# A change to a kernel

A Trainium2 kernel in Tile for eight cores. Each change is traced through the code before it is run; then its result is given, and at the end why.

## The inputs

From the reference program:

~~~python
D_MODEL = 1024
BATCH = 1
SEQ = 2048
DEPTH = 1
D_LRU = D_MODEL // 2
D_CM = D_MODEL - D_LRU
D_MIX = D_LRU + D_CM
LRU_HEADS = 8
LRU_HEAD_DIM = D_LRU // LRU_HEADS
CM_GROUPS = 8
CONV_SHORT = 4
CONV_LONG = 31
LRU_C = 8.0
D_FF = ((8 * D_MODEL + 3 * 256 - 1) // (3 * 256)) * 256
D_IN = 2 * D_LRU + 2 * D_CM
EPS = 1e-6
kernel_name = "hymba_style_rglru_conformer_hybrid"
_drawn_inputs = setup_float32
def setup_float32(seed: int = 0) -> dict:
    key = jax.random.key(0)
    ks = jax.random.split(key, 24)
    f32 = jnp.float32
    def nrm(k, shape, fan_in, scale=1.0):
        return jax.random.normal(k, shape, f32) * (scale * fan_in ** -0.5)
    def gain(k, shape):
        return 1.0 + 0.05 * jax.random.normal(k, shape, f32)
    def bias(k, shape):
        return 0.02 * jax.random.normal(k, shape, f32)
    u = jax.random.uniform(ks[9], (DEPTH, D_LRU), f32, 0.9, 0.999)
    a0 = u ** (1.0 / LRU_C)
    lru_lambda = jnp.log(a0) - jnp.log1p(-a0)
    return {
        "x": jax.random.normal(ks[0], (BATCH, SEQ, D_MODEL), f32),
        "norm_mix": gain(ks[1], (DEPTH, D_MODEL)),
        "w_in": nrm(ks[2], (DEPTH, D_MODEL, D_IN), D_MODEL),
        "conv4_w": nrm(ks[3], (DEPTH, CONV_SHORT, D_LRU), CONV_SHORT),
        "conv4_b": bias(ks[4], (DEPTH, D_LRU)),
        "gate_a_w": nrm(ks[5], (DEPTH, LRU_HEADS, LRU_HEAD_DIM, LRU_HEAD_DIM), LRU_HEAD_DIM),
        "gate_a_b": bias(ks[6], (DEPTH, D_LRU)),
        "gate_x_w": nrm(ks[7], (DEPTH, LRU_HEADS, LRU_HEAD_DIM, LRU_HEAD_DIM), LRU_HEAD_DIM),
        "gate_x_b": bias(ks[8], (DEPTH, D_LRU)),
        "lru_lambda": lru_lambda,
        "dw31_w": nrm(ks[10], (DEPTH, CONV_LONG, D_CM), CONV_LONG),
        "dw31_b": bias(ks[11], (DEPTH, D_CM)),
        "cm_ln_g": gain(ks[12], (DEPTH, D_CM)),
        "cm_ln_b": bias(ks[13], (DEPTH, D_CM)),
        "out_norm_lru": gain(ks[14], (DEPTH, D_LRU)),
        "out_norm_cm": gain(ks[15], (DEPTH, D_CM)),
        "w_out": nrm(ks[16], (DEPTH, D_MIX, D_MODEL), D_MIX, 0.5),
        "norm_ffn": gain(ks[17], (DEPTH, D_MODEL)),
        "w_gate": nrm(ks[18], (DEPTH, D_MODEL, D_FF), D_MODEL),
        "w_up": nrm(ks[19], (DEPTH, D_MODEL, D_FF), D_MODEL),
        "w_down": nrm(ks[20], (DEPTH, D_FF, D_MODEL), D_FF, 0.5),
        "norm_final": gain(ks[21], (D_MODEL,)),
    }
def setup_float32(seed=0):
    import zlib
    import numpy as np
    out = dict(_drawn_inputs(seed))
    spreads = {}
    factors = {'gate_a_b': 8.0,
     'gate_x_b': 8.0,
     'dw31_b': 4.316,
     'cm_ln_g': 2.988,
     'cm_ln_b': 8.0,
     'out_norm_lru': 4.092,
     'out_norm_cm': 3.473,
     'norm_ffn': 3.088}
    for name, (base, spread) in spreads.items():
        noise = np.random.default_rng([zlib.crc32(name.encode()), seed]).standard_normal(out[name].shape)
        drawn = base * np.exp(spread * noise) if base else spread * noise
        out[name] = __import__('jax').numpy.asarray(drawn.astype(out[name].dtype))
    for name, factor in factors.items():
        out[name] = (out[name] * factor).astype(out[name].dtype)
    return out
def setup_inputs():
    return {k: jnp.asarray(v).astype(jnp.bfloat16) for k, v in setup_float32(0).items()}
~~~

## The kernel

This version passes the check below. Lines that stand in the diff are not repeated here, as marked.

~~~python
import math
from contextlib import ExitStack
import numpy as np
import concourse.bass as bass
import concourse.tile as tile
from concourse import mybir
from concourse.libnrt import PhysicalAddress, get_dma_mask_from_physical
from concourse.masks import make_identity
# ... lines 9 to 14 stand in the diff
GROUPS = [list(range(8))]
S = 2048
D = 1024
T = 256
H = 30
W = T + H
# ... lines 21 to 27 stand in the diff
def kernel(tc, ins, outs):
    nc = tc.nc
    out = outs[0]
    x = ins["x"]
    pe, dve, act, pool_e, sp = nc.tensor, nc.vector, nc.scalar, nc.gpsimd, nc.sync
    es = ExitStack()
    with es:
        es.enter_context(nc.allow_non_contiguous_dma(reason="small parameter columns"))
        keep = es.enter_context(tc.tile_pool(name="keep", bufs=1))
        ps = es.enter_context(tc.tile_pool(name="ps", bufs=8, space=bass.MemoryType.PSUM))
# ... lines 38 to 79 stand in the diff
            masks[r, 8:16] = masks[r, :8]
            masks[r, 8] = 0.0
            masks[r, 16:24] = [0.0] + [1.0] * 7
            masks[r, 24] = 1.0 if r else 0.0
        mtab = nc.inline_tensor(masks, name="core_masks")
# ... lines 85 to 183 stand in the diff
        dve.tensor_scalar(dd[:], wv[:], 1.0, 1e-30, OP.subtract, OP.max)
        dve.tensor_tensor(lw[:], lw[:], ee[:], OP.mult)
        dve.reciprocal(dd[:], dd[:])
        dve.tensor_tensor(lw[:], lw[:], dd[:], OP.mult)
# ... lines 188 to 214 stand in the diff
            if j % 2 == 0:
# ... lines 216 to 243 stand in the diff
        def conv4(jj):
            b = bank()
            for j2 in range(2):
# ... lines 247 to 260 stand in the diff
                act.activation(t1[:, j, :], ba[:, sl], ACT.Tanh, scale=0.5, bias=gab[:, j : j + 1], accum_out=s1[:, j : j + 1])
                act.activation(t2[:, j, :], bx[:, sl], ACT.Tanh, scale=0.5, bias=gxb[:, j : j + 1])
            for j2 in range(2):
# ... lines 264 to 272 stand in the diff
            act.activation(bb[:, s2], bb[:, s2], ACT.Sqrt, scale=-0.25)
            dve.tensor_tensor(bb[:, s2], bb[:, s2], ic[:, s2], OP.mult)
            for j in range(jj * 2, jj * 2 + 2):
# ... lines 276 to 294 stand in the diff
            pe.transpose(b[:8, :128], pay[:], identf[:])
# ... lines 296 to 321 stand in the diff
        dve.tensor_tensor(fa[:], fa[:], mbc(16), OP.add)
# ... lines 323 to 391 stand in the diff
        wu2 = late.tile([128, 8, FF - F1 * 128], BF, name="wu2")
        for b2 in range((NF - F1) // 2):
            sl = slice(b2 * 256, (b2 + 1) * 256)
            gsl = slice(F1 * 128 + b2 * 256, F1 * 128 + (b2 + 1) * 256)
            sp.dma_start(out=wg2[:, :, sl], in_=w_g[:, :, gsl])
            sp.dma_start(out=wu2[:, :, sl], in_=w_u[:, :, gsl])
        wd = late.tile([128, NF, D], BF, name="wd")
# ... lines 399 to 416 stand in the diff
        x2gt = late.tile([128, D], F32, name="x2gt")
        sc2 = late.tile([128, 512], BF, name="sc2")
        sf = late.tile([128, 4], F32, name="sf")
        rf = late.tile([128, 2], F32, name="rf")
        outv = out[0].rearrange("(r t p) d -> p t r d", r=8, t=2)
        with tc.collective(replica_groups=GROUPS, shared_outs=[recv[:]], sems=2) as cc:
            for t in range(2):
                for dh in range(2):
                    sl = slice(dh * 512, dh * 512 + 512)
                    b = bank()
                    for f in range(NF):
                        pe.matmul(b[:], fT[:, f, t * 128 : t * 128 + 128], wd[:, f, sl], start=(f == 0), stop=(f == NF - 1))
                    dve.tensor_tensor(x2t[:, sl], b[:], x1[:, t, sl], OP.add)
# ... lines 430 to 438 stand in the diff
                        if t == 0:
                            cc.wait_entry_barrier(synchronizes=[recv[:]])
                        cc.wait_inc(cc.sems[t], total_incs(arm), acquire=[recv[:, t]])
                        sp.dma_start(out=outv[:, t, 0, :], in_=o[:, t, :])
                        sp.dma_start(out=outv[:, t, 1:8, :], in_=recv[:, t])
                    else:
                        dst, mask = route(arm, arm.logical - rank)
                        cc.remote_dma(recv[:, t, rank - 1, :], o[:, t, :], remote_sem=cc.sems[t], pid=dst.pnc, routing_id=dst.rid, dma_engine_mask=mask)
def route(arm, target_logical):
    dst = PhysicalAddress.from_phys(logical_to_physical_core_id(target_logical, arm.node_id_4), node_id=arm.node_id_4)
    return dst, get_dma_mask_from_physical(arm.pa.phys, dst.phys)
def total_incs(arm):
    base = arm.logical - arm.logical % 8
    dst = logical_to_physical_core_id(base, arm.node_id_4)
    return sum(bin(get_dma_mask_from_physical(logical_to_physical_core_id(base + r, arm.node_id_4), dst)).count("1") for r in range(1, 8))
~~~

## The check

Each version is built for the chip and then run in the instruction-level simulator with its race detector on. The run must end, and the outputs must be finite and agree with the reference within bounds. A version can fail by a data race, a semaphore race, a deadlock, NaN or inf, wrong values, a read of memory that it has not written, or a refusal by the build. The simulator fills memory that was never written with NaN and refuses most reads of bytes that still belong to an earlier tile. Tile gives a tile its slot at its first write; tiles of one tag take their slots in the order in which the code first writes them, while other ready work may be reordered; a deadlock over slots is found when the kernel is built. The race detector takes semaphore waits and drains, with what follows from them, as order. Queue order serves between TensorE's matmuls and transposes, except in the row-tile case below; on another engine it does not order a compute instruction's write after an earlier compute instruction's read, whatever the distance. It also counts as data races, when nothing orders them, two engines on one PSUM bank and 32-partition quadrant, reads included; two matmuls from different row tiles of one tiling mode into one bank and quadrant; and two Pool instructions in which different Q7 cores both read or both write the same 16 partitions, the cores being counted from each operand's start partition. A wait on an engine's compute instruction covers its earlier compute instructions. Most reads of SBUF or PSUM bytes last written under another tensor's name are refused, padding included.

## Change 1, to the kernel above

~~~diff
--- before.py
+++ after.py
@@ -9,6 +9,7 @@
 from concourse.replica_groups import logical_to_physical_core_id
 BF = mybir.dt.bfloat16
 F32 = mybir.dt.float32
+I32 = mybir.dt.int32
 ACT = mybir.ActivationFunctionType
 OP = mybir.AluOpType
 ET = mybir.EngineType
@@ -21,7 +22,8 @@
 WP = 288
 FF = 2816
 NF = FF // 128
-F1 = 12
+F1 = 14
+FA = 6
 EPS = 1e-6
 def input_shard_spec():
     return {}
@@ -38,42 +40,57 @@
         dram = es.enter_context(tc.tile_pool(name="dram", bufs=1, space=bass.MemoryType.DRAM))
         def bank(name="bank"):
             return ps.tile([128, 512], F32, name=name, tag="b")
-        pid = sp.partition_id()
+        es.enter_context(tc.manual_schedule(engines={ET.PE, ET.Activation, ET.DVE, ET.Pool, ET.SP}))
         xt = keep.tile([128, 2, D], BF, name="xt")
         wg1 = keep.tile([128, 8, F1 * 128], BF, name="wg1")
         wu1 = keep.tile([128, 8, F1 * 128], BF, name="wu1")
-        x1 = keep.tile([128, 2, D], F32, name="x1")
+        x1 = keep.tile([128, 2, D], BF, name="x1")
         ident = keep.tile([128, 128], BF, name="ident")
         gfin = keep.tile([128, D], BF, name="gfin")
-        nffn = keep.tile([128, 8], F32, name="nffn")
+        h2 = keep.tile([128, 8, T], BF, name="h2")
+        pc2 = keep.tile([128, 28], F32, name="pc2")
+        nffn = pc2[:, 20:28]
         mix = tc.tile_pool(name="mix", bufs=1)
         mx = mix.__enter__()
         win = mx.tile([128, 8, 2048], BF, name="win")
+        xh = mx.tile([H, D], BF, name="xh")
+        hT = mx.tile([128, 8, W], BF, name="hT")
+        scr = mx.tile([128, D], BF, name="scr")
+        scr2 = mx.tile([128, D], BF, name="scr2")
+        L = mx.tile([8, 16, 4, 32], BF, name="L")
+        d4 = mx.tile([128, 4, 4, 128], BF, name="d4")
+        xl = mx.tile([128, 4, T + 3], BF, name="xl")
+        cT = mx.tile([128, 4, T], BF, name="cT")
+        G = mx.tile([128, 4, WP], BF, name="G")
+        tg = mx.tile([128, 2, W], BF, name="tg")
+        t1 = mx.tile([128, 4, T], F32, name="t1")
+        t2 = mx.tile([128, 4, T], BF, name="t2")
+        th = mx.tile([128, 4, T], BF, name="th")
+        aa = mx.tile([128, 4, T], F32, name="aa")
+        R = mx.tile([128, 16, 284], BF, name="R")
+        W4 = mx.tile([128, 16, 8, 32], BF, name="W4")
         wout = mx.tile([128, 8, D], BF, name="wout")
-        xh = mx.tile([H, D], BF, name="xh")
+        pid = sp.partition_id()
         for t in range(2):
             sp.dma_start(out=xt[:, t, :], in_=x[0, bass.ds(pid * T + t * 128, 128), :])
         sp.dma_start(out=xh[:], in_=x[0, bass.ds(((pid + 7) % 8) * T + (T - H), H), :])
         w_in = ins["w_in"][0].rearrange("(k p) c -> p k c", p=128)
         for lo, hi in ((0, 256), (256, 512), (1024, 1280), (1536, 1792), (1280, 1536), (1792, 2048), (512, 1024)):
             sp.dma_start(out=win[:, :, lo:hi], in_=w_in[:, :, lo:hi])
-        sp.dma_start(out=wout[:], in_=ins["w_out"][0].rearrange("(k p) c -> p k c", p=128))
         w_g = ins["w_gate"][0].rearrange("(k p) c -> p k c", p=128)
         w_u = ins["w_up"][0].rearrange("(k p) c -> p k c", p=128)
-        for b in range(F1 // 2):
+        w_o = ins["w_out"][0].rearrange("(k p) c -> p k c", p=128)
+        def ffn_load(b):
             sl = slice(b * 256, (b + 1) * 256)
             sp.dma_start(out=wg1[:, :, sl], in_=w_g[:, :, sl])
             sp.dma_start(out=wu1[:, :, sl], in_=w_u[:, :, sl])
-        make_identity(nc, ident[:])
-        epsc = keep.tile([128, 1], F32, name="epsc")
-        pool_e.memset(epsc[:], EPS)
-        def column(key, n, view):
-            raw = mx.tile([128, n], BF, name="raw_" + key)
-            pool_e.dma_start(out=raw[:], in_=view)
-            return raw
-        def vec(key):
-            return column(key, 4, ins[key][0].rearrange("(j p) -> p j", p=128))
-        nmix_r = column("norm_mix", 8, ins["norm_mix"][0].rearrange("(k p) -> p k", p=128))
+        ffn_load(0)
+        PT1 = mx.tile([40, 128], BF, name="PT1")
+        PT2 = mx.tile([28, 128], BF, name="PT2")
+        act.dma_start(out=PT1[0:8], in_=ins["norm_mix"][0].rearrange("(k p) -> k p", p=128))
+        act.dma_start(out=PT1[8:24], in_=ins["conv4_w"][0].rearrange("k (j p) -> (k j) p", p=128))
+        for i, key in enumerate(("conv4_b", "gate_a_b", "gate_x_b", "lru_lambda")):
+            act.dma_start(out=PT1[24 + 4 * i : 28 + 4 * i], in_=ins[key][0].rearrange("(j p) -> j p", p=128))
         masks = np.zeros((8, 25), np.float32)
         for r in range(8):
             masks[r, :8] = [1.0 if s < r else 0.0 for s in range(8)]
@@ -85,99 +102,91 @@
         msk = mx.tile([128, 25], F32, name="msk")
         gpid = pool_e.partition_id()
         pool_e.dma_start(out=msk[:], in_=mtab[bass.ds(gpid, 1), :].to_broadcast([128, 25]))
-        c4_r = mx.tile([128, 4, 4], BF, name="c4_r")
-        for k in range(4):
-            pool_e.dma_start(out=c4_r[:, k, :], in_=ins["conv4_w"][0, k].rearrange("(j p) -> p j", p=128))
-        c4b_r = vec("conv4_b")
+        make_identity(nc, ident[:])
         gw = mx.tile([128, 2, 4, 128], BF, name="gw")
-        pool_e.memset(gw[:], 0.0)
+        dve.memset(gw[:], 0.0)
+        dve.memset(L[:], 0.0)
+        dw = ins["dw31_w"][0]
+        for sh in range(4):
+            n = 7 if sh == 3 else 8
+            pool_e.dma_start(out=L[0:n, :, sh, :], in_=dw[sh : sh + 4 * (n - 1) + 1 : 4].rearrange("g (a c) -> g a c", c=32))
         for gi, key in enumerate(("gate_a_w", "gate_x_w")):
             gv = ins[key][0].rearrange("(j h) i o -> h i j o", h=2)
             for h in range(2):
                 pool_e.dma_start(out=gw[64 * h : 64 * h + 64, gi, :, 64 * h : 64 * h + 64], in_=gv[h])
-        lam_r = vec("lru_lambda")
-        gab_r = vec("gate_a_b")
-        gxb_r = vec("gate_x_b")
-        L = mx.tile([8, 16, 4, 32], BF, name="L")
-        pool_e.memset(L[:], 0.0)
-        dw = ins["dw31_w"][0]
-        for sh in range(4):
-            n = 7 if sh == 3 else 8
-            pool_e.dma_start(out=L[0:n, :, sh, :], in_=dw[sh : sh + 4 * (n - 1) + 1 : 4].rearrange("g (a c) -> g a c", c=32))
-        d31b_r = vec("dw31_b")
-        lng_r = vec("cm_ln_g")
-        lnb_r = vec("cm_ln_b")
-        onl_r = vec("out_norm_lru")
-        onc_r = vec("out_norm_cm")
-        nffn_r = column("norm_ffn", 8, ins["norm_ffn"][0].rearrange("(k p) -> p k", p=128))
-        pool_e.dma_start(out=gfin[:], in_=ins["norm_final"][:].partition_broadcast(128))
         identf = mx.tile([128, 128], F32, name="identf")
         make_identity(nc, identf[:])
+        for i, key in enumerate(("dw31_b", "cm_ln_g", "cm_ln_b", "out_norm_lru", "out_norm_cm")):
+            pool_e.dma_start(out=PT2[4 * i : 4 * i + 4], in_=ins[key][0].rearrange("(j p) -> j p", p=128))
+        pool_e.dma_start(out=PT2[20:28], in_=ins["norm_ffn"][0].rearrange("(k p) -> k p", p=128))
         ones_m = mx.tile([128, 128], BF, name="ones_m")
-        pool_e.memset(ones_m[:], 1.0 / 512)
-        ones1 = mx.tile([128, 1], BF, name="ones1")
-        pool_e.memset(ones1[:], 1.0)
-        hT = mx.tile([128, 8, W], BF, name="hT")
-        nmix = mx.tile([128, 8], F32, name="nmix")
-        dve.tensor_copy(nmix[:], nmix_r[:])
-        scr = mx.tile([128, D], BF, name="scr")
+        dve.memset(ones_m[:], 1.0 / 512)
+        ones_f = mx.tile([128, 128], BF, name="ones_f")
+        dve.memset(ones_f[:], 1.0)
+        ones1 = ones_f[:, 0:1]
+        warm = mx.tile([128, 512], BF, name="warm")
+        dve.memset(warm[:], 0.0)
         ss = mx.tile([128, 3], F32, name="ss")
-        scr2 = mx.tile([128, D], BF, name="scr2")
-        def rsqrt(r, ssq, npart=128, n=D):
-            act.activation(r, ssq, ACT.Sqrt, scale=1.0 / n, bias=epsc[:npart])
-            dve.reciprocal(r, r)
-        def rstd_diag(dst, ssq, n, npart, extra=None):
-            r = mx.tile([128, 1], F32, name="rs_" + dst.tensor.name)
-            rsqrt(r[:npart], ssq, npart)
-            if extra is not None:
-                pool_e.tensor_tensor(r[:npart], r[:npart], extra, OP.mult)
-            dve.tensor_scalar(dst, ident[:npart, :npart], r[:npart], None, OP.mult)
-        dg = [mx.tile([128, 128], BF, name=f"dg{t}") for t in range(2)]
+        dve.memset(ss[:], 1.0)
+        dve.memset(G[:, :, W:], 0.0)
+        def rsqrt(pool, ssq, n, w, name, npart=128):
+            v = pool.tile([128, w], F32, name=name + "_v")[:npart]
+            y = pool.tile([128, w], F32, name=name + "_y")[:npart]
+            q = pool.tile([128, w], F32, name=name + "_q")[:npart]
+            dve.tensor_scalar(v, ssq, 1.0 / n, EPS, OP.mult, OP.add)
+            dve.tensor_scalar(q.bitcast(I32), v.bitcast(I32), 1, None, OP.logical_shift_right)
+            dve.tensor_scalar(y.bitcast(I32), q.bitcast(I32), -1, 0x5F3759DF, OP.mult, OP.add)
+            for _ in range(3):
+                dve.tensor_tensor(q, y, y, OP.mult)
+                dve.tensor_tensor(q, q, v, OP.mult)
+                dve.tensor_scalar(q, q, -0.5, 1.5, OP.mult, OP.add)
+                dve.tensor_tensor(y, y, q, OP.mult)
+            return y
+        b = bank()
+        for i in range(10):
+            pe.matmul(b[:], warm[:, 0:128], warm[:], start=True, stop=True)
+        act.activation(scr[:], xt[:, 0, :], ACT.Square, accum_out=ss[:, 0:1])
+        dve.scalar_tensor_tensor(scr2[:], xt[:, 1, :], 1.0, xt[:, 1, :], OP.mult, OP.mult, accum_out=ss[:, 1:2])
+        act.activation(scr[:H], xh[:], ACT.Square, accum_out=ss[:H, 2:3])
+        b = bank()
+        pe.matmul(b[:, :40], PT1[:], ident[:40, :40], start=True, stop=True)
+        pc1 = mx.tile([128, 40], F32, name="pc1")
+        dve.tensor_copy(pc1[:], b[:, :40])
+        nmix, c4, c4b, gabx, lam = pc1[:, 0:8], pc1[:, 8:24], pc1[:, 24:28], pc1[:, 28:36], pc1[:, 36:40]
+        rx = rsqrt(mx, ss[:], D, 3, "rx")
+        dve.tensor_tensor(rx[:, 2:3], rx[:, 2:3], msk[:, 24:25], OP.mult)
+        dg = mx.tile([128, 2, 128], BF, name="dg")
         dgh = mx.tile([H, H], BF, name="dgh")
-        act.activation(scr[:], xt[:, 0, :], ACT.Square, accum_out=ss[:, 0:1])
-        rstd_diag(dg[0][:], ss[:, 0:1], D, 128)
-        dve.scalar_tensor_tensor(scr2[:], xt[:, 1, :], 1.0, xt[:, 1, :], OP.mult, OP.mult, accum_out=ss[:, 1:2])
-        rstd_diag(dg[1][:], ss[:, 1:2], D, 128)
-        act.activation(scr[:H], xh[:], ACT.Square, accum_out=ss[:H, 2:3])
-        rstd_diag(dgh[:], ss[:H, 2:3], D, H, extra=msk[:H, 24:25])
-        def nmix_bc(n):
-            return nmix[:].unsqueeze(2).to_broadcast([128, 8, n])
-        for t in range(2):
-            for kh in range(2):
+        for t in range(2):
+            dve.tensor_scalar(dg[:, t], ident[:], rx[:, t : t + 1], None, OP.mult)
+        dve.tensor_scalar(dgh[:], ident[:H, :H], rx[:H, 2:3], None, OP.mult)
+        for kh in range(2):
+            for t in range(2):
                 b = bank()
                 for k4 in range(4):
                     k = kh * 4 + k4
-                    pe.matmul(b[:, k4 * 128 : k4 * 128 + 128], xt[:, t, k * 128 : k * 128 + 128], dg[t][:], start=True, stop=True)
-                o = hT[:, kh * 4 : kh * 4 + 4, H + t * 128 : H + t * 128 + 128]
-                dve.tensor_tensor(o, b[:].rearrange("p (k n) -> p k n", k=4), nmix[:, kh * 4 : kh * 4 + 4].unsqueeze(2).to_broadcast([128, 4, 128]), OP.mult)
-        b = bank()
-        for k in range(8):
-            pe.matmul(b[:, k * H : k * H + H], xh[:, k * 128 : k * 128 + 128], dgh[:], start=True, stop=True)
-        dve.tensor_tensor(hT[:, :, 0:H], b[:, : 8 * H].rearrange("p (k n) -> p k n", k=8), nmix[:].unsqueeze(2).to_broadcast([128, 8, H]), OP.mult)
-        def f32col(raw, name, scale=None):
-            o = mx.tile(list(raw.shape), F32, name=name)
-            if scale is None:
-                dve.tensor_copy(o[:], raw[:])
-            else:
-                dve.tensor_scalar(o[:], raw[:], scale, None, OP.mult)
-            return o
-        c4 = f32col(c4_r, "c4")
-        c4b = f32col(c4b_r, "c4b")
-        gab = f32col(gab_r, "gab", 0.5)
-        gxb = f32col(gxb_r, "gxb", 0.5)
-        d31b = f32col(d31b_r, "d31b")
-        lng = f32col(lng_r, "lng")
-        lnb = f32col(lnb_r, "lnb")
-        dve.tensor_copy(nffn[:], nffn_r[:])
-        lam = f32col(lam_r, "lam")
-        nl = mx.tile([128, 4], F32, name="nl")
-        ee = mx.tile([128, 4], F32, name="ee")
-        wv = mx.tile([128, 4], F32, name="wv")
-        lw = mx.tile([128, 4], F32, name="lw")
-        dd = mx.tile([128, 4], F32, name="dd")
-        nsp4 = mx.tile([128, 4], F32, name="nsp4")
-        dve.tensor_scalar(nl[:], lam[:], -1.0, None, OP.mult)
-        dve.tensor_tensor(nl[:], nl[:], lam[:], OP.min)
+                    pe.matmul(b[:, k4 * 128 : k4 * 128 + 128], xt[:, t, k * 128 : k * 128 + 128], dg[:, t], start=True, stop=True)
+                if t == 0:
+                    o = hT[:, kh * 4 : kh * 4 + 4, H + t * 128 : H + t * 128 + 128]
+                    dve.tensor_tensor(o, b[:].rearrange("p (k n) -> p k n", k=4), nmix[:, kh * 4 : kh * 4 + 4].unsqueeze(2).to_broadcast([128, 4, 128]), OP.mult)
+                else:
+                    for k4 in range(4):
+                        k = kh * 4 + k4
+                        act.activation(hT[:, k, H + t * 128 : H + t * 128 + 128], b[:, k4 * 128 : k4 * 128 + 128], ACT.Identity, scale=nmix[:, k : k + 1])
+            if kh == 0:
+                b = bank()
+                for k in range(8):
+                    pe.matmul(b[:, k * H : k * H + H], xh[:, k * 128 : k * 128 + 128], dgh[:], start=True, stop=True)
+                dve.tensor_tensor(hT[:, :, 0:H], b[:, : 8 * H].rearrange("p (k n) -> p k n", k=8), nmix.unsqueeze(2).to_broadcast([128, 8, H]), OP.mult)
+        hb = mx.tile([128, 8], F32, name="hb")
+        dve.tensor_scalar(hb[:], gabx, 0.5, None, OP.mult)
+        gab, gxb = hb[:, 0:4], hb[:, 4:8]
+        for k in range(4):
+            for j in range(4):
+                dve.tensor_scalar(d4[:, k, j, :], ident[:], c4[:, 4 * k + j : 4 * k + j + 1], None, OP.mult)
+        nl, ee, wv, lw, dd, nsp4 = (mx.tile([128, 4], F32, name=n) for n in ("nl", "ee", "wv", "lw", "dd", "nsp4"))
+        dve.tensor_scalar(nl[:], lam, -1.0, None, OP.mult)
+        dve.tensor_tensor(nl[:], nl[:], lam, OP.min)
         act.activation(ee[:], nl[:], ACT.Exp)
         dve.tensor_scalar(wv[:], ee[:], 1.0, None, OP.add)
         act.activation(lw[:], wv[:], ACT.Ln)
@@ -188,27 +197,12 @@
         dve.tensor_scalar(dd[:], ee[:], -0.5, 1.0, OP.mult, OP.add)
         dve.tensor_tensor(dd[:], dd[:], ee[:], OP.mult)
         dve.tensor_tensor(lw[:], lw[:], dd[:], OP.max)
-        dve.tensor_scalar(dd[:], lam[:], -1.0, 0.0, OP.mult, OP.max)
+        dve.tensor_scalar(dd[:], lam, -1.0, 0.0, OP.mult, OP.max)
         dve.tensor_tensor(lw[:], lw[:], dd[:], OP.add)
         dve.tensor_scalar(nsp4[:], lw[:], -4.0, None, OP.mult)
-        d4 = mx.tile([128, 4, 4, 128], BF, name="d4")
-        for k in range(4):
-            for j in range(4):
-                dve.tensor_scalar(d4[:, k, j, :], ident[:], c4[:, k, j : j + 1], None, OP.mult)
-        b = bank()
-        for jq in range(16):
-            pe.matmul(b[:, jq * 8 : jq * 8 + 8], L[:, jq].rearrange("g s c -> g (s c)"), ident[:8, :8], start=True, stop=True)
-        w31 = mx.tile([128, 16, 8], F32, name="w31")
-        dve.tensor_scalar(w31[:], b[:, :128].rearrange("p (a g) -> p a g", a=16), 0.5, None, OP.mult)
-        mk32 = mx.tile([128, 32], F32, name="mk32")
-        dve.tensor_reduce(mk32[:], identf[:].rearrange("p (s c) -> p c s", s=4), mybir.AxisListType.X, OP.add)
-        W4 = mx.tile([128, 16, 8, 32], BF, name="W4")
-        for jq in range(16):
-            pool_e.tensor_tensor(W4[:, jq], mk32[:].unsqueeze(1).to_broadcast([128, 8, 32]), w31[:, jq].unsqueeze(2).to_broadcast([128, 8, 32]), OP.mult)
         def inproj(b, n, col, off):
             for k in range(8):
                 pe.matmul(b[:, :n], win[:, k, col : col + 128], hT[:, k, off : off + n], start=(k == 0), stop=(k == 7))
-        xl = mx.tile([128, 4, T + 3], BF, name="xl")
         for j in range(4):
             b = bank()
             inproj(b, T + 3, j * 128, H - 3)
@@ -216,28 +210,22 @@
                 act.activation(xl[:, j], b[:, : T + 3], ACT.Identity)
             else:
                 dve.tensor_copy(xl[:, j], b[:, : T + 3])
-        G = mx.tile([128, 4, WP], BF, name="G")
-        dve.memset(G[:, :, W:], 0.0)
         gd = dram.tile([512, WP], BF, name="gd")
-        R = mx.tile([128, 16, 284], BF, name="R")
         gdv = gd[:].rearrange("(a c) u -> c a u", c=32)
-        tg = mx.tile([128, 2, W], BF, name="tg")
-        def vg(j):
+        def vg_pe(j):
             bv = bank()
             inproj(bv, W, 1024 + j * 128, 0)
             bg = bank()
             inproj(bg, W, 1536 + j * 128, 0)
+            return bv, bg
+        def vg_out(j, bb2):
+            bv, bg = bb2
             act.activation(tg[:, j % 2], bg[:, :W], ACT.Tanh, scale=0.5)
             dve.scalar_tensor_tensor(G[:, j, :W], tg[:, j % 2], 1.0, bv[:, :W], OP.add, OP.mult)
         def bounce(j0, j1):
-            pool_e.dma_start(out=gd[j0 * 128 : j1 * 128, :].rearrange("(j p) u -> p j u", p=128), in_=G[:, j0:j1, :])
+            sp.dma_start(out=gd[j0 * 128 : j1 * 128, :].rearrange("(j p) u -> p j u", p=128), in_=G[:, j0:j1, :])
             for s in range(4):
-                pool_e.dma_start(out=R[32 * s : 32 * s + 32, 4 * j0 : 4 * j1, :], in_=gdv[:, 4 * j0 : 4 * j1, s : s + 284])
-        cT = mx.tile([128, 4, T], BF, name="cT")
-        t1 = mx.tile([128, 4, T], F32, name="t1")
-        t2 = mx.tile([128, 4, T], F32, name="t2")
-        aa = mx.tile([128, 4, T], F32, name="aa")
-        th = mx.tile([128, 4, T], F32, name="th")
+                (sp if s < 2 else pool_e).dma_start(out=R[32 * s : 32 * s + 32, 4 * j0 : 4 * j1, :], in_=gdv[:, 4 * j0 : 4 * j1, s : s + 284])
         bb, ic, hl = th, t2, t1
         s1 = mx.tile([128, 4], F32, name="s1")
         pay = mx.tile([128, 8], F32, name="pay")
@@ -247,14 +235,17 @@
                 j = jj * 2 + j2
                 for k in range(4):
                     pe.matmul(b[:, j2 * T : j2 * T + T], d4[:, k, j, :], xl[:, j, k : k + T], start=(k == 0), stop=(k == 3))
-                act.activation(cT[:, j, :], b[:, j2 * T : j2 * T + T], ACT.Identity, bias=c4b[:, j : j + 1])
-        def gates(jj):
+                dve.tensor_scalar(cT[:, j, :], b[:, j2 * T : j2 * T + T], c4b[:, j : j + 1], None, OP.add)
+        def gates_pe(jj):
             ba, bx = bank(), bank()
             for j2 in range(2):
                 j = jj * 2 + j2
                 sl = slice(j2 * T, j2 * T + T)
                 pe.matmul(ba[:, sl], gw[:, 0, j, :], cT[:, j, :], start=True, stop=True)
                 pe.matmul(bx[:, sl], gw[:, 1, j, :], cT[:, j, :], start=True, stop=True)
+            return ba, bx
+        def gates_out(jj, bs):
+            ba, bx = bs
             for j2 in range(2):
                 j = jj * 2 + j2
                 sl = slice(j2 * T, j2 * T + T)
@@ -264,9 +255,10 @@
                 j = jj * 2 + j2
                 act.activation(aa[:, j, :], t1[:, j, :], ACT.Exp, scale=nsp4[:, j : j + 1], bias=nsp4[:, j : j + 1])
                 act.activation(th[:, j, :], t1[:, j, :], ACT.Tanh, scale=nsp4[:, j : j + 1], bias=nsp4[:, j : j + 1])
+        def gates_mul(jj):
             s2 = slice(jj * 2, jj * 2 + 2)
             dve.scalar_tensor_tensor(ic[:, s2], t2[:, s2], 1.0, cT[:, s2], OP.add, OP.mult)
-            act.activation(t1[:, s2], aa[:, s2], ACT.Square)
+            dve.tensor_tensor(t1[:, s2], aa[:, s2], aa[:, s2], OP.mult)
             dve.scalar_tensor_tensor(bb[:, s2], t1[:, s2], 1.0, th[:, s2], OP.add, OP.mult)
         def scan_local(jj):
             s2 = slice(jj * 2, jj * 2 + 2)
@@ -276,19 +268,52 @@
                 dve.tensor_tensor_scan(hl[:, j, :], aa[:, j, :], bb[:, j, :], 0.0, OP.mult, OP.add)
             dve.tensor_copy(pay[:, 4 + jj * 2 : 6 + jj * 2], hl[:, s2, T - 1])
         conv4(0)
-        vg(0)
+        v0 = vg_pe(0)
+        vg_out(0, v0)
         conv4(1)
-        gates(0)
-        vg(1)
-        gates(1)
-        scan_local(0)
-        scan_local(1)
+        g0 = gates_pe(0)
+        gates_out(0, g0)
+        b = bank()
+        for jq in range(16):
+            pe.matmul(b[:, jq * 8 : jq * 8 + 8], L[:, jq].rearrange("g s c -> g (s c)"), ident[:8, :8], start=True, stop=True)
+        w31 = mx.tile([128, 16, 8], F32, name="w31")
+        dve.tensor_scalar(w31[:], b[:, :128].rearrange("p (a g) -> p a g", a=16), 0.5, None, OP.mult)
+        mk32 = mx.tile([128, 32], F32, name="mk32")
+        dve.tensor_reduce(mk32[:], identf[:].rearrange("p (s c) -> p c s", s=4), mybir.AxisListType.X, OP.add)
+        for jq in range(16):
+            pool_e.tensor_tensor(W4[:, jq], mk32[:].unsqueeze(1).to_broadcast([128, 8, 32]), w31[:, jq].unsqueeze(2).to_broadcast([128, 8, 32]), OP.mult)
+        v1 = vg_pe(1)
+        g1 = gates_pe(1)
+        vg_out(1, v1)
         bounce(0, 2)
+        for q in range(2):
+            sp.dma_start(out=wout[:, 4 * q : 4 * q + 4], in_=w_o[:, 4 * q : 4 * q + 4])
+        gates_mul(0)
+        gates_out(1, g1)
+        gates_mul(1)
+        v2 = vg_pe(2)
+        vg_out(2, v2)
+        v3 = vg_pe(3)
+        vg_out(3, v3)
+        bounce(2, 4)
         sA = mx.tile([128, 4], F32, name="sA")
         dve.scalar_tensor_tensor(sA[:], s1[:], float(T), nsp4[:], OP.add, OP.mult)
         act.activation(pay[:, 0:4], sA[:], ACT.Exp)
+        b = bank()
+        pe.matmul(b[:, :28], PT2[:], ident[:28, :28], start=True, stop=True)
+        dve.tensor_copy(pc2[:], b[:, :28])
+        d31b, lng, lnb, ong = pc2[:, 0:4], pc2[:, 4:8], pc2[:, 8:12], pc2[:, 12:20]
+        scan_local(0)
+        scan_local(1)
+        gl = mx.tile([128, 4, T], BF, name="gl")
         payT = mx.tile([8, 128], F32, name="payT")
         every = mx.tile([8, 8, 128], F32, name="every")
+        def glru(j):
+            b = bank()
+            inproj(b, T, 512 + j * 128, H)
+            act.activation(gl[:, j, :], b[:, :T], ACT.Gelu_apprx_tanh)
+        for j in range(4):
+            glru(j)
         with tc.collective(replica_groups=GROUPS, shared_outs=[every[:]], sems=1) as cc:
             (recv,) = cc.sems
             b = bank()
@@ -296,26 +321,24 @@
             dve.tensor_copy(payT[:], b[:8, :128])
             inc = cc.remote_dma_broadcast_einops(every[:], payT[:], remote_sem=recv, repeat="R p f -> S p R f")
             cc.wait_inc(recv, inc, acquire=[every[:]])
-        vg(2)
-        vg(3)
-        bounce(2, 4)
-        gl = mx.tile([128, 4, T], BF, name="gl")
+        for b_ in range(1, F1 // 2):
+            ffn_load(b_)
+        for k in range(8):
+            dve.tensor_scalar(wout[:, k, :], wout[:, k, :], ong[:, k : k + 1], None, OP.mult)
+        dT = mx.tile([128, 4, T], BF, name="dT")
+        def conv31(j):
+            b = bank()
+            for g in range(8):
+                for q in range(4):
+                    pe.matmul(b[32 * q : 32 * q + 32, :T], W4[:, 4 * j + q, g, :], R[:, 4 * j + q, 4 * g : 4 * g + T], start=(g == 0), stop=(g == 7), tile_position=(0, 32 * q))
+            act.activation(dT[:, j, :], b[:, :T], ACT.Identity, bias=d31b[:, j : j + 1])
         for j in range(4):
-            b = bank()
-            inproj(b, T, 512 + j * 128, H)
-            act.activation(gl[:, j, :], b[:, :T], ACT.Gelu_apprx_tanh)
-        ong = mx.tile([128, 8], F32, name="ong")
-        dve.tensor_copy(ong[:, 0:4], onl_r[:])
-        dve.tensor_copy(ong[:, 4:8], onc_r[:])
-        for k in range(8):
-            pool_e.tensor_scalar(wout[:, k, :], wout[:, k, :], ong[:, k : k + 1], None, OP.mult)
+            conv31(j)
         b = bank()
         for r in range(8):
             pe.transpose(b[:, r * 8 : r * 8 + 8], every[:, r, :], identf[:8, :8])
         ev = b[:, :64].rearrange("p (r q j) -> p q j r", r=8, q=2)
-        fa = mx.tile([128, 4, 8], F32, name="fa")
-        fh = mx.tile([128, 4, 8], F32, name="fh")
-        fo = mx.tile([128, 4, 8], F32, name="fo")
+        fa, fh, fo = (mx.tile([128, 4, 8], F32, name=n) for n in ("fa", "fh", "fo"))
         def mbc(lo):
             return msk[:, lo : lo + 8].unsqueeze(1).to_broadcast([128, 4, 8])
         dve.scalar_tensor_tensor(fa[:], ev[:, 0], -1.0, mbc(8), OP.add, OP.mult)
@@ -323,69 +346,72 @@
         dve.tensor_tensor(fh[:], ev[:, 1], mbc(0), OP.mult)
         dve.tensor_tensor_scan(fo[:].rearrange("p j r -> p (j r)"), fa[:].rearrange("p j r -> p (j r)"), fh[:].rearrange("p j r -> p (j r)"), 0.0, OP.mult, OP.add)
         yl = mx.tile([128, 4, T], BF, name="yl")
+        sq = mx.tile([128, 4, T], BF, name="sq")
         for j in range(4):
             dve.tensor_tensor_scan(yl[:, j, :], aa[:, j, :], bb[:, j, :], fo[:, j, 7:8], OP.mult, OP.add)
             dve.tensor_tensor(yl[:, j, :], yl[:, j, :], gl[:, j, :], OP.mult)
-        sq = mx.tile([128, 4, T], BF, name="sq")
-        pool_e.tensor_tensor(sq[:], yl[:], yl[:], OP.mult)
-        dT = mx.tile([128, 4, T], BF, name="dT")
-        for j in range(4):
-            b = bank()
-            for g in range(8):
-                for q in range(4):
-                    pe.matmul(b[32 * q : 32 * q + 32, :T], W4[:, 4 * j + q, g, :], R[:, 4 * j + q, 4 * g : 4 * g + T], start=(g == 0), stop=(g == 7), tile_position=(0, 32 * q))
-            act.activation(dT[:, j, :], b[:, :T], ACT.Identity, bias=d31b[:, j : j + 1])
-        bm = bank()
-        for j in range(4):
-            pe.matmul(bm[:, :T], ones_m[:], dT[:, j, :], start=(j == 0), stop=(j == 3))
+            act.activation(sq[:, j, :], yl[:, j, :], ACT.Square)
         dc = mx.tile([128, 4, T], BF, name="dc")
-        dve.tensor_tensor(dc[:], dT[:], bm[:, :T].unsqueeze(1).to_broadcast([128, 4, T]), OP.subtract)
         sqd = mx.tile([128, 4, T], BF, name="sqd")
-        act.activation(sqd[:], dc[:], ACT.Square)
-        bv = bank()
-        for j in range(4):
-            pe.matmul(bv[:, :T], ones_m[:], sqd[:, j, :], start=(j == 0), stop=(j == 3))
-        rv = mx.tile([128, T], F32, name="rv")
-        act.activation(rv[:], bv[:, :T], ACT.Sqrt, bias=epsc[:])
-        dve.reciprocal(rv[:], rv[:])
-        nd = dc
-        dve.tensor_tensor(nd[:], dc[:], rv[:].unsqueeze(1).to_broadcast([128, 4, T]), OP.mult)
         yc = mx.tile([128, 4, T], BF, name="yc")
-        for j in range(4):
-            act.activation(yc[:, j, :], nd[:, j, :], ACT.Silu, scale=lng[:, j : j + 1], bias=lnb[:, j : j + 1])
-        sqc = sqd
-        dve.tensor_tensor(sqc[:], yc[:], yc[:], OP.mult)
-        def ssq_rstd(sqt, t, name):
-            b = bank()
-            for j in range(4):
-                pe.matmul(b[:, 0:1], sqt[:, j, t * 128 : t * 128 + 128], ones1[:], start=(j == 0), stop=(j == 3))
-            r = mx.tile([128, 1], F32, name=name)
-            rsqrt(r[:], b[:, 0:1], n=512)
-            return r
-        def outproj(y, t, base, r, src):
+        x1a = mx.tile([128, 2, D], F32, name="x1a")
+        dg2 = mx.tile([128, 2, 128], BF, name="dg2")
+        dgl = mx.tile([128, 2, 128], BF, name="dgl")
+        def half(t):
+            return slice(t * 128, t * 128 + 128)
+        def ssq(sqt, name):
+            b = bank()
+            for t in range(2):
+                for j in range(4):
+                    pe.matmul(b[:, t : t + 1], sqt[:, j, half(t)], ones1, start=(j == 0), stop=(j == 3))
+            return rsqrt(mx, b[:, 0:2], 512, 2, name)
+        def outproj(y, t, base, r, src, dst):
             for dh in range(2):
                 b = bank()
                 sl = slice(dh * 512, dh * 512 + 512)
                 for j in range(4):
-                    pe.matmul(b[:], y[:, j, t * 128 : t * 128 + 128], wout[:, base + j, sl], start=(j == 0), stop=(j == 3))
-                dve.scalar_tensor_tensor(x1[:, t, sl], b[:], r[:], src[:, t, sl], OP.mult, OP.add)
-        for t in range(2):
-            outproj(yl, t, 0, ssq_rstd(sq, t, f"rl{t}"), xt)
-        h2 = keep.tile([128, 8, T], BF, name="h2")
-        x1b = mx.tile([128, 2, D], BF, name="x1b")
-        ss2 = mx.tile([128, 2], F32, name="ss2")
-        dg2 = [mx.tile([128, 128], BF, name=f"dg2{t}") for t in range(2)]
-        for t in range(2):
-            outproj(yc, t, 4, ssq_rstd(sqc, t, f"rc{t}"), x1)
-            act.activation(scr[:], x1[:, t, :], ACT.Square, accum_out=ss2[:, t : t + 1])
-            pool_e.tensor_copy(x1b[:, t, :], x1[:, t, :])
-            rstd_diag(dg2[t][:], ss2[:, t : t + 1], D, 128)
+                    pe.matmul(b[:], y[:, j, half(t)], wout[:, base + j, sl], start=(j == 0), stop=(j == 3))
+                dve.scalar_tensor_tensor(dst[:, t, sl], b[:], r[:, t : t + 1], src[:, t, sl], OP.mult, OP.add)
+        rl = ssq(sq, "rl")
+        bm = bank()
+        for j in range(4):
+            pe.matmul(bm[:, :T], ones_m[:], dT[:, j, :], start=(j == 0), stop=(j == 3))
+        for t in range(2):
+            dve.tensor_tensor(dc[:, :, half(t)], dT[:, :, half(t)], bm[:, half(t)].unsqueeze(1).to_broadcast([128, 4, 128]), OP.subtract)
+            act.activation(sqd[:, :, half(t)], dc[:, :, half(t)], ACT.Square)
+        outproj(yl, 0, 0, rl, xt, x1a)
+        rv = ssq(sqd, "rv")
+        outproj(yl, 1, 0, rl, xt, x1a)
+        for t in range(2):
+            dve.tensor_scalar(dgl[:, t], ident[:], rv[:, t : t + 1], None, OP.mult)
+        bv = bank()
+        for t in range(2):
+            pe.matmul(bv[:, half(t)], ones_f[:], dgl[:, t], start=True, stop=True)
+        for t in range(2):
+            dve.tensor_tensor(dc[:, :, half(t)], dc[:, :, half(t)], bv[:, half(t)].unsqueeze(1).to_broadcast([128, 4, 128]), OP.mult)
+            for j in range(4):
+                act.activation(yc[:, j, half(t)], dc[:, j, half(t)], ACT.Silu, scale=lng[:, j : j + 1], bias=lnb[:, j : j + 1])
+            dve.tensor_tensor(sqd[:, :, half(t)], yc[:, :, half(t)], yc[:, :, half(t)], OP.mult)
+        rc = ssq(sqd, "rc")
+        ss2 = mx.tile([128, 2, 2], F32, name="ss2")
+        ss3 = mx.tile([128, 2], F32, name="ss3")
+        for t in range(2):
+            outproj(yc, t, 4, rc, x1a, x1)
+            for dh in range(2):
+                act.activation(scr[:, dh * 512 : dh * 512 + 512], x1[:, t, dh * 512 : dh * 512 + 512], ACT.Square, accum_out=ss2[:, t, dh : dh + 1])
+            dve.tensor_tensor(ss3[:, t : t + 1], ss2[:, t, 0:1], ss2[:, t, 1:2], OP.add)
+            rf2 = rsqrt(mx, ss3[:, t : t + 1], D, 1, f"rn{t}")
+            dve.tensor_scalar(dg2[:, t], ident[:], rf2, None, OP.mult)
             for kh in range(2):
                 b = bank()
                 for k4 in range(4):
                     k = kh * 4 + k4
-                    pe.matmul(b[:, k4 * 128 : k4 * 128 + 128], x1b[:, t, k * 128 : k * 128 + 128], dg2[t][:], start=True, stop=True)
-                dve.tensor_tensor(h2[:, kh * 4 : kh * 4 + 4, t * 128 : t * 128 + 128], b[:].rearrange("p (k n) -> p k n", k=4), nffn[:, kh * 4 : kh * 4 + 4].unsqueeze(2).to_broadcast([128, 4, 128]), OP.mult)
+                    pe.matmul(b[:, k4 * 128 : k4 * 128 + 128], x1[:, t, k * 128 : k * 128 + 128], dg2[:, t], start=True, stop=True)
+                if kh == 0:
+                    dve.tensor_tensor(h2[:, 0:4, half(t)], b[:].rearrange("p (k n) -> p k n", k=4), nffn[:, 0:4].unsqueeze(2).to_broadcast([128, 4, 128]), OP.mult)
+                else:
+                    for k4 in range(4):
+                        act.activation(h2[:, 4 + k4, half(t)], b[:, half(k4)], ACT.Identity, scale=nffn[:, 4 + k4 : 5 + k4])
         mix.__exit__(None, None, None)
         late = es.enter_context(tc.tile_pool(name="late", bufs=1, reuse_waits="tile"))
         wg2 = late.tile([128, 8, FF - F1 * 128], BF, name="wg2")
@@ -399,18 +425,26 @@
         w_d = ins["w_down"][0].rearrange("(k p) c -> p k c", p=128)
         for b2 in range(11):
             sp.dma_start(out=wd[:, 2 * b2 : 2 * b2 + 2, :], in_=w_d[:, 2 * b2 : 2 * b2 + 2, :])
+        pool_e.dma_start(out=gfin[:], in_=ins["norm_final"][:].partition_broadcast(128))
         fT = late.tile([128, NF, T], BF, name="fT")
         work = es.enter_context(tc.tile_pool(name="work", bufs=3))
-        for f in range(NF):
+        def ffn(f, c):
             bg, bu = bank(), bank()
+            n = c.stop - c.start
             wg, wu, c0 = (wg1, wu1, f * 128) if f < F1 else (wg2, wu2, (f - F1) * 128)
             for k in range(8):
-                pe.matmul(bg[:, :T], wg[:, k, c0 : c0 + 128], h2[:, k, :], start=(k == 0), stop=(k == 7))
+                pe.matmul(bg[:, :n], wg[:, k, c0 : c0 + 128], h2[:, k, c], start=(k == 0), stop=(k == 7))
             for k in range(8):
-                pe.matmul(bu[:, :T], wu[:, k, c0 : c0 + 128], h2[:, k, :], start=(k == 0), stop=(k == 7))
+                pe.matmul(bu[:, :n], wu[:, k, c0 : c0 + 128], h2[:, k, c], start=(k == 0), stop=(k == 7))
             sg = work.tile([128, T], BF, name="sg")
-            act.activation(sg[:], bg[:, :T], ACT.Silu)
-            dve.tensor_tensor(fT[:, f, :], sg[:], bu[:, :T], OP.mult)
+            act.activation(sg[:, :n], bg[:, :n], ACT.Silu)
+            dve.tensor_tensor(fT[:, f, c], sg[:, :n], bu[:, :n], OP.mult)
+        for f in range(FA):
+            ffn(f, half(0))
+        for f in range(FA):
+            ffn(f, half(1))
+        for f in range(FA, NF):
+            ffn(f, slice(0, T))
         recv = late.tile([128, 2, 7, D], BF, name="recv")
         o = late.tile([128, 2, D], BF, name="o")
         x2t = late.tile([128, D], F32, name="x2t")
@@ -430,9 +464,9 @@
                     act.activation(sc2[:], x2t[:, sl], ACT.Square, accum_out=sf[:, 2 * t + dh : 2 * t + dh + 1])
                     dve.tensor_tensor(x2gt[:, sl], x2t[:, sl], gfin[:, sl], OP.mult)
                 dve.tensor_tensor(rf[:, t : t + 1], sf[:, 2 * t : 2 * t + 1], sf[:, 2 * t + 1 : 2 * t + 2], OP.add)
-                rsqrt(rf[:, t : t + 1], rf[:, t : t + 1])
-                dve.tensor_scalar(o[:, t, 0:512], x2gt[:, 0:512], rf[:, t : t + 1], None, OP.mult)
-                dve.tensor_scalar(o[:, t, 512:], x2gt[:, 512:], rf[:, t : t + 1], None, OP.mult)
+                rfy = rsqrt(late, rf[:, t : t + 1], D, 1, f"rf{t}")
+                dve.tensor_scalar(o[:, t, 0:512], x2gt[:, 0:512], rfy, None, OP.mult)
+                dve.tensor_scalar(o[:, t, 512:], x2gt[:, 512:], rfy, None, OP.mult)
                 for arm in tc.SwitchCoreId([ET.Pool, ET.SP], n=256):
                     rank = arm.logical % 8
                     if rank == 0:
~~~

### Trace

1. Hunks in order.
 - Header: `I32`; `F1` 12 to 14; `FA = 6`.
 - Setup: `tc.manual_schedule` over five engines; `x1` bf16; `h2`, `pc2` in `keep`; large `mx` tiles declared early; `t2`, `th` bf16.
 - Parameters: column loads replaced by `PT1[40,128]`, `PT2[28,128]` and two matmuls against `ident`.
 - Norms: `rsqrt` becomes an integer seed with three Newton rounds on DVE; `epsc` goes; `ss` is preset; `warm` matmuls added.
 - Mixer: `vg` and `gates` split into PE and output parts; `conv4` evacuates on DVE; `bounce` uses SP and Pool; `wout` scaled on DVE; collective moved after `glru`.
 - Tail: `x1a`, `dgl`, `ssq`, halves by `half(t)`; the FFN split at `FA`; final `rsqrt(late, ...)`.

2. Are the packed parameters in the columns the readers expect? `PT1[0:8]` is norm_mix, `PT1[8:24]` is `(k j)`, so row 8 + 4k + j. The bias loop writes rows 24, 28, 32, 36. The product `PT1.T @ ident[:40,:40]` is `[128,40]`, and `c4[:, 4 * k + j]` matches for k=0 j=0 (column 8), k=2 j=1 (17), k=3 j=3 (23). `gabx` is 28:36 and `lam` 36:40. For `PT2`, rows 12:20 are the two output norms and 20:28 norm_ffn, as `ong` and `nffn` read. All 40 and 28 rows are DMA-written, so no contraction row is unwritten. `nffn` is only a view; `pc2` is copied before its first read in the `h2` loop.

3. Is `ss` read where it was never written? Only 30 rows of column 2 come from `act.activation(scr[:H], ...)`. `dve.memset(ss[:], 1.0)` fills the other 98 rows first, so rsqrt there is 1. The mask then multiplies finite values, and `dgh` uses `rx[:H]` only.

4. Does the integer seed survive DVE's arithmetic? The Trainium skill states that VectorE computes in fp32, integers exact only below 2^24. `q` is about 2^29, so `q * -1 + 0x5F3759DF` loses low bits, around 64 in an int32 near 1.6e9. In a float's bits that is a relative error near 1e-5, far below the seed's own 3 percent. The shift is its own instruction with no arithmetic second op, so raw-bit mode serves it. Three Newton rounds bring 3.4e-2 to about 1.7e-3, 5e-6, then fp32 noise. EPS sits in `v`, so zero input cannot divide.

5. Does program order on five engines meet a slot cycle in the eight banks? The bad case is a bank's ninth successor first written before that bank's last reader. `vg_pe(1)` takes two banks, `gates_pe(1)` two; `vg_out(1)` frees the first pair and `gates_out(1, g1)` the second, before `vg_pe(2)`. The warm bank has ten PE writes and no reader. In the tail, `rl`, `bm`, two `outproj` banks, `rv`, two more and `bv` are each read before eight later first writes. Every wait therefore points backward in program order.

6. Two engines on one bank? In the `hT` loop t=0 is read by DVE alone, t=1 by ACT alone. `bg` goes to ACT and `bv` to DVE in separate tiles. In `conv4`, PE fills columns 256:512 while DVE reads 0:256 of the same tile; Tile tracks overlap by bank and serializes the pair. `ssq` closes group t=0 before t=1's `start` clears the bank's bits, and nothing accumulates onto column 0 afterwards, so the PSUM rule on `first_mm` does no harm.

7. Do the aliases hold? `ic` is `t2`, `bb` is `th`, `hl` is `t1`. `gates_mul` needs `t1` as the square of `aa` after ACT has read `t1` for Exp and Tanh; those reads are earlier and tracked. `bb` is (a²+1)·tanh(z) = a²−1, nonpositive, so Sqrt with scale −0.25 has a nonnegative argument. `scan_local` then overwrites `t1`. The bf16 `th` costs about 2^-9 relative.

8. Does the layer norm keep its value? `rv[:, t]` holds rsqrt(sum/512 + EPS) per token; `ones_f.T @ dgl` gives bv[m,n] = rv[n] on every partition. The old form used `ones_m` with EPS as bias, the same quantity up to bf16 rounding in `dgl`. `sqd` is rewritten after PE's read, a tracked hazard.

9. FFN loads: `ffn_load(0)` plus 1 to 6 fill 14·128 = 1792 columns; `wg2` has 1024, filled by four steps of 256. f=0 reads 0:128, f=13 reads 1664:1792, f=14 starts `wg2` at 0, f=21 ends at 1024. For f<6 both halves write `fT`; f≥6 writes 0:256. `R` is read to 28+256 = 284, its width.

10. Space, bytes per partition, padded to 32. `keep`: 4096+28672+28672+4096+256+2048+4096+128 = 72064. `mx` from `win` to `wout`: 105216. `PT1` to `warm` adds 4736 (109952). Statistics, `pc1`, `dg`, `dgh`, `hb`, lambda columns, `w31`, `mk32`, `s1`, `pay`, `sA`: 1824 (111776). `gl`, `payT`, `every`, `dT`: 8704 (120480). `fa` to `yc`: 10624 (131104). `x1a`, `dg2`, `dgl`: 9216 (140320). The remaining norm columns, `ss2` and `ss3`: 544 (140864). The total is 212928. The Trainium skill's 224 minus 16 KiB is 212992, so 64 bytes remain, though the page says "≈208". A further reserve of more than 64 bytes would overrun, but no printed line shows one.

11. Operand legality: Pool reads `w31` and `mk32`, both SBUF; PSUM pairs with one SBUF tensor in every two-input DVE line; matmuls pair bf16 with bf16, or fp32 with fp32 in the `pay` and `every` transposes. `x1` in bf16 serves directly as the stationary operand.

12. Weighing: no race, stale read or wrong index followed from the lines. The possible faults rank as a refusal for space (64 bytes of slack) first, then tolerance from bf16 `x1` and `dgl`. The riskiest new access is the partly filled `ss` read by `rsqrt`, closed by `dve.memset(ss[:], 1.0)`. The forecast is a pass, with the space total as the main doubt.

Verdict before the run: it passes the check (chance of passing: 69 in 100).

### Result

The version was refused by the build.

~~~text
ValueError: Not enough space for pool "mix" with 137.5625 kb per partition, max_allocated=0 in MemoryType.SB. There was 137.46875 kb per partition left
Pool allocated at kernel.py:66
~~~

## Trying a fix

Step 10 counted this: its 140864 bytes for `mx` are the message's 137.5625 kb. The 137.46875 kb left are 140768, so 96 are missing. `rsqrt` names fresh `_v` and `_q` scratch per call in `mx`; six calls can share one pair, since only `y` outlives a call.

~~~diff
--- before.py
+++ after.py
@@ -131,7 +131,7 @@
         dve.memset(G[:, :, W:], 0.0)
         def rsqrt(pool, ssq, n, w, name, npart=128):
-            v = pool.tile([128, w], F32, name=name + "_v")[:npart]
+            v = pool.tile([128, w], F32, name="rs_v")[:npart]
             y = pool.tile([128, w], F32, name=name + "_y")[:npart]
-            q = pool.tile([128, w], F32, name=name + "_q")[:npart]
+            q = pool.tile([128, w], F32, name="rs_q")[:npart]
             dve.tensor_scalar(v, ssq, 1.0 / n, EPS, OP.mult, OP.add)
             dve.tensor_scalar(q.bitcast(I32), v.bitcast(I32), 1, None, OP.logical_shift_right)
~~~

Twelve padded 32-byte slots in `mx` become two, saving 320 bytes: 140544 against 140768. Reuse adds waits only on earlier DVE instructions, so no slot cycle arises, and each call reads only columns it wrote. `late` with `work` needs about 132864 bytes and fits. What remains is a fault that the refusal hid, in the bank order under `manual_schedule` or in tolerance. A pass is more likely than not. Chance of passing: 73 in 100.

The patched version passed the check.

The run confirms that the refusal is gone, that sharing the scratch keeps the outputs within bounds, and that no other fault was hidden behind it; it was not run on a chip. The patch cures the fault. It gives up separate scratch for each call, so each call's first writes wait for earlier DVE work. By the sum either renamed tile alone saves 160 bytes, more than the 96 missing, which no run tested.

## Why change 1 failed

The rule is the pool allocator's and comes from the message: a pool that exceeds the SBUF left beside the pools still open is refused. Here that is `keep`, which stays open while `mix` is.

In the first kernel `F1 = 12` made `wg1` and `wu1` together 8192 bytes smaller, against 4096 more for its fp32 `x1`, and `rsqrt` worked in place with no scratch.

On a chip. The build refuses this version, so no program exists and nothing reaches a chip.

The trace in hindsight. Step 10 went wrong only in the limit. Its 72064 for `keep` agrees with the printed shapes. It then set 212928 against 212992 and wrote "64 bytes remain", although the Trainium skill gives the usable size only as ≈208 KiB.

The message implies 140768 + 72064 = 212832 for the two pools, 160 bytes below that limit. What holds the 160 bytes is not named by the message.

The assumption left unchecked was that an approximate capacity is exact and that nothing outside the two pools occupies SBUF. A margin smaller than the rounding of the figure should have turned the forecast to a refusal.

Step 12 did rank the refusal for space first, but chose a pass. Its other doubt, tolerance from bf16 `x1` and `dgl`, did not come true: the patched version keeps both and passed. Step 3 holds a false value that changes nothing: with `ss` at 1.0 and `n` at 1024, `rsqrt` gives about 32 in the 98 preset rows, not 1, but those rows are finite and `dgh` does not read them. Step 5 is off by one where it names a bank's ninth successor: with eight banks the eighth can already find every slot held. Its conclusion stands, since the patched version keeps the bank order and was built.

To carry over. When a change adds or enlarges tiles in pools that are open together, add all those pools in padded bytes per partition, and treat a margin of a few dozen bytes against the ≈208 KiB figure as a likely refusal, since that figure is approximate.
